# A change to a kernel

A Trainium2 kernel in Tile for eight cores. Each change is traced through the code before it is run; then its result is given, and at the end why.

## The inputs

From the reference program:

~~~python
D_MODEL = 1024
BATCH = 1
SEQ = 512
DEPTH = 1
MIX_WIDTH = 512
RG_BLOCKS = 8
RG_BLOCK = MIX_WIDTH // RG_BLOCKS
RG_C = 8.0
CONV_WIDTH = 4
SB_HEADS = 8
SB_HEAD_DIM = MIX_WIDTH // SB_HEADS
Q_BLOCK = 128
HG_HEADS = 4
HG_KEY_DIM = MIX_WIDTH // HG_HEADS
HG_VAL_DIM = MIX_WIDTH // HG_HEADS
HG_CHUNK = 64
D_FF = 4 * D_MODEL
N_BRANCH = 3
N_NORMS = 4
EPS = 1e-6
LB_FLOOR = 1e-30
IN_WIDTHS = (MIX_WIDTH,) * 8 + (D_MODEL,) * 3
D_IN = 8 * MIX_WIDTH + 3 * D_MODEL
kernel_name = "hybrid_rglru_stickbreak_hgrn2_trunk"
_drawn_inputs = setup_float32
def setup_float32(seed: int = 0) -> dict:
    key = jax.random.key(0)
    ks = jax.random.split(key, 20)
    f32 = jnp.float32
    nrm = lambda k, s: jax.random.normal(k, s, f32)
    x = nrm(ks[0], (BATCH, SEQ, D_MODEL))
    ln_gains = 1.0 + 0.02 * nrm(ks[1], (DEPTH, N_NORMS, D_MODEL))
    w_in = nrm(ks[2], (DEPTH, D_MODEL, D_IN)) * D_MODEL ** -0.5
    conv_w = nrm(ks[3], (DEPTH, CONV_WIDTH, MIX_WIDTH)) * CONV_WIDTH ** -0.5
    conv_b = 0.01 * nrm(ks[4], (DEPTH, MIX_WIDTH))
    rg_w_a = nrm(ks[5], (DEPTH, RG_BLOCKS, RG_BLOCK, RG_BLOCK)) * RG_BLOCK ** -0.5
    rg_b_a = 0.01 * nrm(ks[6], (DEPTH, MIX_WIDTH))
    rg_w_x = nrm(ks[7], (DEPTH, RG_BLOCKS, RG_BLOCK, RG_BLOCK)) * RG_BLOCK ** -0.5
    rg_b_x = 0.01 * nrm(ks[8], (DEPTH, MIX_WIDTH))
    u = jax.random.uniform(ks[9], (DEPTH, MIX_WIDTH), f32, minval=0.9, maxval=0.999)
    p = u ** (1.0 / RG_C)
    rg_lambda = jnp.log(p) - jnp.log1p(-p)
    lb_logits = 0.1 * nrm(ks[10], (DEPTH, MIX_WIDTH))
    hgrn_norm = 1.0 + 0.02 * nrm(ks[11], (DEPTH, HG_VAL_DIM))
    w_branch = nrm(ks[12], (DEPTH, N_BRANCH, MIX_WIDTH, D_MODEL)) * MIX_WIDTH ** -0.5
    w_out = nrm(ks[13], (DEPTH, D_MODEL, D_MODEL)) * D_MODEL ** -0.5
    w_up = nrm(ks[14], (DEPTH, D_MODEL, D_FF)) * D_MODEL ** -0.5
    w_down = nrm(ks[15], (DEPTH, D_FF, D_MODEL)) * D_FF ** -0.5
    return {"x": x, "ln_gains": ln_gains, "w_in": w_in, "conv_w": conv_w, "conv_b": conv_b,
            "rg_w_a": rg_w_a, "rg_b_a": rg_b_a, "rg_w_x": rg_w_x, "rg_b_x": rg_b_x,
            "rg_lambda": rg_lambda, "lb_logits": lb_logits, "hgrn_norm": hgrn_norm,
            "w_branch": w_branch, "w_out": w_out, "w_up": w_up, "w_down": w_down}
def setup_float32(seed=0):
    import zlib
    import numpy as np
    out = dict(_drawn_inputs(seed))
    spreads = {}
    factors = {}
    for name, (base, spread) in spreads.items():
        noise = np.random.default_rng([zlib.crc32(name.encode()), seed]).standard_normal(out[name].shape)
        drawn = base * np.exp(spread * noise) if base else spread * noise
        out[name] = __import__('jax').numpy.asarray(drawn.astype(out[name].dtype))
    for name, factor in factors.items():
        out[name] = (out[name] * factor).astype(out[name].dtype)
    return out
def setup_inputs():
    return {k: jnp.asarray(v).astype(jnp.bfloat16) for k, v in setup_float32(0).items()}
~~~

## The kernel

This version passes the check below.

~~~python
import math
from concourse import mybir
import concourse.bass as bass
from concourse.masks import make_identity
from concourse.libnrt import PhysicalAddress, logical_to_physical_core_id
from concourse.kernels.custom_comms.operand import get_peer_info
bf = mybir.dt.bfloat16
f32 = mybir.dt.float32
AF = mybir.ActivationFunctionType
ALU = mybir.AluOpType
G8 = [list(range(8))]
ALLC = ("core_a", "core_b", "hbm")
def input_shard_spec():
    return {
        "w_up": (None, None, ALLC),
        "w_down": (None, ALLC, None),
        "conv_w": (None, None, ALLC),
        "conv_b": (None, ALLC),
        "rg_w_a": (None, ALLC, None, None),
        "rg_w_x": (None, ALLC, None, None),
        "rg_b_a": (None, ALLC),
        "rg_b_x": (None, ALLC),
        "rg_lambda": (None, ALLC),
        "hgrn_norm": (None, "hbm"),
    }
def kernel(tc, ins, outs):
    nc = tc.nc
    out = outs[0]
    ds = bass.ds
    V, S, P, T = nc.vector, nc.scalar, nc.gpsimd, nc.tensor
    x = ins["x"][0]
    w_in = ins["w_in"][0]
    with tc.sbuf_pool(name="sb", bufs=1) as sb, tc.psum_pool(name="ps", bufs=7) as pp, \
            tc.psum_pool(name="acc", bufs=1) as pa, \
            tc.manual_schedule(engines={mybir.EngineType.PE, mybir.EngineType.Activation, mybir.EngineType.Pool, mybir.EngineType.DVE}):
        def ps(shape, dt=f32):
            return pp.tile(shape, dt, name="bank")
        xb = [sb.tile([128, 1024], bf, name=f"xin{b}") for b in range(4)]
        lam = sb.tile([128, 1], bf, name="lam")
        g0r = sb.tile([8, 128], bf, name="g0r")
        with nc.allow_non_contiguous_dma(reason="small per-channel vectors"):
            for h in range(2):
                nc.gpsimd.dma_start(out=lam[h * 64:(h + 1) * 64, :],
                                    in_=ins["rg_lambda"][0].rearrange("(p o) -> p o", o=1))
        nc.gpsimd.dma_start(out=g0r[:], in_=ins["ln_gains"][0, 0].rearrange("(k p) -> k p", p=128))
        def xload(b):
            nc.sync.dma_start(out=xb[b][:], in_=x[b * 128:(b + 1) * 128, :])
        for b in range(4):
            xload(b)
        pid = nc.partition_id()
        win = sb.tile([128, 8, 1024], bf, name="win", tag="big16")
        head = pid // 2
        def wload(eng, c0, n, off):
            eng.dma_start(out=win[:, :, c0:c0 + n],
                          in_=w_in[:, ds(off, n)].rearrange("(k p) n -> p k n", p=128))
        cw = sb.tile([64, 4], bf, name="cw")
        cb = sb.tile([128, 1], bf, name="cb")
        bax = sb.tile([128, 2], bf, name="bax")
        hgn = sb.tile([128, 1], bf, name="hgn")
        wax = sb.tile([128, 128], bf, name="wax")
        wload(nc.sync, 0, 64, pid * 64 + 2560)
        wload(nc.sync, 64, 64, pid * 64 + 2048)
        cols = [(128, 1536), (192, None), (320, 512), (384, 1024), (448, 0), (512, 3584)]
        cols += [(576 + hc * 192 + c * 64, 4096 + c * 1024 + hc * 512) for hc in range(2) for c in range(3)]
        def col(src):
            return src.rearrange("(p o) -> p o", o=1)
        lo, hi = slice(0, 64), slice(64, 128)
        small_loads = [(cw[:], ins["conv_w"][0].rearrange("k p -> p k")), (hgn[hi, :], col(ins["hgrn_norm"][0])), (cb[lo, :], col(ins["conv_b"][0])),
                       (cb[hi, :], col(ins["conv_b"][0]))]
        for h in (lo, hi):
            small_loads += [(wax[h, 0:64], ins["rg_w_a"][0, 0]), (wax[h, 64:128], ins["rg_w_x"][0, 0])]
        for h in (lo, hi):
            small_loads += [(bax[h, 0:1], col(ins["rg_b_a"][0])), (bax[h, 1:2], col(ins["rg_b_x"][0]))]
        with nc.allow_non_contiguous_dma(reason="small per-channel vectors"):
            for (c0, off), (dst, src) in zip(cols, small_loads):
                if off is None:
                    wload(nc.sync, c0, 128, head * 128 + 3072)
                else:
                    wload(nc.sync, c0, 64, pid * 64 + off)
                nc.sync.dma_start(out=dst, in_=src)
        wb = sb.tile([128, 3, 4, 1024], bf, name="wb", tag="big24")
        wo = sb.tile([128, 8, 1024], bf, name="wo")
        xo = sb.tile([128, 512], bf, name="xo")
        gb = sb.tile([128, 2, 512], bf, name="gb")
        g3 = sb.tile([128, 256], bf, name="g3")
        def wbload(br):
            nc.sync.dma_start(out=wb[:, br], in_=ins["w_branch"][0, br].rearrange("(j p) n -> p j n", p=128))
        wbload(0)
        wbload(1)
        wbload(2)
        for h in range(2):
            nc.sync.dma_start(out=xo[h * 64:(h + 1) * 64, :], in_=x[ds(pid * 64, 64), h * 512:(h + 1) * 512])
            nc.sync.dma_start(out=gb[h * 64:(h + 1) * 64],
                              in_=ins["ln_gains"][0, 1:3, h * 512:(h + 1) * 512][None].to_broadcast([64, 2, 512]))
        for q in range(4):
            nc.sync.dma_start(out=g3[q * 32:(q + 1) * 32],
                              in_=ins["ln_gains"][0, 3:4, q * 256:(q + 1) * 256].to_broadcast([32, 256]))
        def woload(h):
            nc.sync.dma_start(out=wo[:, :, h * 512:(h + 1) * 512],
                              in_=ins["w_out"][0].rearrange("(k p) n -> p k n", p=128)[:, :, h * 512:(h + 1) * 512])
        woload(0)
        zerom = sb.tile([128, 512], bf, name="zerom")
        V.memset(zerom[:], 0.0)
        nhalf = sb.tile([128, 1], f32, name="nhalf")
        V.memset(nhalf[:], -0.5)
        euler = sb.tile([128, 1], f32, name="euler")
        V.memset(euler[:], math.exp(-1.0))
        ident = sb.tile([128, 128], bf, name="ident")
        make_identity(nc, ident[:])
        negm = sb.tile([128, 128], bf, name="negm")
        P.affine_select(out=negm[:], in_=zerom[:, 0:128], pattern=[[-1, 128]], compare_op=ALU.is_gt, fill=-1e30,
                        base=0, channel_multiplier=1)
        onesm = sb.tile([128, 128], bf, name="onesm")
        V.memset(onesm[:], 1.0)
        masks = sb.tile([128, 6, 32], bf, name="masks")
        V.memset(masks[0:32, 1:6, :], 0.0)
        A3 = sb.tile([128, 4, 128], bf, name="A3")
        V.memset(A3[:], 0.0)
        epst = sb.tile([128, 1], f32, name="epst")
        V.memset(epst[:], 1e-6)
        warm = ps([128, 512])
        for _ in range(10):
            T.matmul(warm[:], zerom[:, 0:128], zerom[:], start=True, stop=True)
        dsg = sb.tile([128, 1], f32, name="dsg")
        S.activation(out=dsg[:], in_=onesm[:, 0:1], func=AF.Ln)
        hT = sb.tile([128, 8, 512], bf, name="hT", tag="big8")
        fqps = ps([128, 512])
        vi = sb.tile([128, 4, 192], bf, name="vi")
        invs, tps = {}, {}
        g0f = sb.tile([128, 8], f32, name="g0f")
        g0p = ps([128, 8], bf)
        T.transpose(g0p[:], g0r[:], ident[0:8, 0:8])
        lamf = sb.tile([128, 1], f32, name="lamf")
        la = sb.tile([128, 1], f32, name="la")
        NA = 2
        def square(b):
            junk = sb.tile([128, 1024], bf, name="junk", bufs=2)
            ssq = sb.tile([128, 2], f32, name=f"ssq{b}")
            inv = sb.tile([128, 1], f32, name=f"inv{b}")
            if b < 2:
                S.activation(out=junk[:, 0:512], in_=xb[b][:, 0:512], func=AF.Square, accum_out=ssq[:, 0:1])
                V.scalar_tensor_tensor(out=junk[:, 512:1024], in0=xb[b][:, 512:1024], scalar=1.0,
                                       in1=xb[b][:, 512:1024], op0=ALU.mult, op1=ALU.mult, accum_out=ssq[:, 1:2])
                P.tensor_scalar(out=inv[:], in0=ssq[:, 0:1], scalar1=ssq[:, 1:2], scalar2=1024e-6, op0=ALU.add,
                                op1=ALU.add)
            else:
                S.activation(out=junk[:], in_=xb[b][:], func=AF.Square, accum_out=ssq[:, 0:1])
                P.tensor_scalar(out=inv[:], in0=ssq[:, 0:1], scalar1=1.0, scalar2=1024e-6, op0=ALU.mult, op1=ALU.add)
            P.tensor_tensor(out=inv[:], in0=inv[:], in1=nhalf[:], op=ALU.pow)
            invs[b] = inv
        def xscale(b):
            xs = sb.tile([128, 1024], bf, name="xs", bufs=2)
            V.tensor_scalar(out=xs[:], in0=xb[b][:], scalar1=invs[b][:], scalar2=None, op0=ALU.mult)
            tp = [ps([128, NA, 128], bf), ps([128, 8 - NA, 128], bf)]
            for k in range(8):
                T.transpose(tp[0][:, k, :] if k < NA else tp[1][:, k - NA, :], xs[:, k * 128:(k + 1) * 128], ident[:])
            tps[b] = tp
        def evac(b):
            t = slice(b * 128, (b + 1) * 128)
            for k in range(NA):
                S.activation(out=hT[:, k, t], in_=tps[b][0][:, k, :], func=AF.Copy, scale=g0f[:, k:k + 1])
            V.tensor_tensor(out=hT[:, NA:8, t], in0=tps[b][1][:],
                            in1=g0f[:, NA:8, None].to_broadcast([128, 8 - NA, 128]), op=ALU.mult)
        def fq(b):
            t = slice(b * 128, (b + 1) * 128)
            for k in range(8):
                T.matmul(fqps[:, t], win[:, k, 0:128], hT[:, k, t], start=(k == 0), stop=(k == 7))
        def vv(b):
            t = slice(b * 128, (b + 1) * 128)
            for k in range(8):
                T.matmul(vps[b // 2][:, b % 2, :], hT[:, k, t], win[:, k, 128:320], start=(k == 0), stop=(k == 7))
        def proj(c0):
            p_ = ps([128, 512])
            for k in range(8):
                T.matmul(p_[:], win[:, k, c0:c0 + 128], hT[:, k, :], start=(k == 0), stop=(k == 7))
            return p_
        square(0)
        square(1)
        square(2)
        xscale(0)
        V.tensor_scalar(out=g0f[:], in0=g0p[:], scalar1=32.0, scalar2=None, op0=ALU.mult)
        xscale(1)
        evac(0)
        S.activation(out=la[:], in_=lam[:], func=AF.Abs)
        P.tensor_tensor(out=la[:], in0=euler[:], in1=la[:], op=ALU.pow)
        square(3)
        fq(0)
        xscale(2)
        evac(1)
        S.activation(out=la[:], in_=la[:], func=AF.Ln, bias=1.0)
        S.activation(out=dsg[:], in_=zerom[:, 0:1], func=AF.Sigmoid)
        fq(1)
        xscale(3)
        evac(2)
        evac(3)
        V.tensor_copy(out=lamf[:], in_=lam[:])
        gsc = sb.tile([128, 1], f32, name="gsc")
        V.memset(gsc[0:64, :], 1.0)
        V.tensor_copy(out=gsc[64:128, :], in_=hgn[64:128, :])
        xr = sb.tile([128, 515], bf, name="xr")
        V.memset(xr[:, 0:3], 0.0)
        cwf = sb.tile([64, 4], f32, name="cwf")
        V.tensor_copy(out=cwf[:], in_=cw[:])
        dg = sb.tile([64, 4, 64], bf, name="dg")
        for k in range(4):
            V.tensor_scalar(out=dg[:, k, :], in0=ident[0:64, 0:64], scalar1=cwf[:, k:k + 1], scalar2=None,
                            op0=ALU.mult)
        pair = sb.tile([128, 128], f32, name="pair")
        quad = sb.tile([128, 128], f32, name="quad")
        for t_, w in ((pair, 64), (quad, 32)):
            for o in range(0, 128, w):
                V.tensor_copy(out=t_[o:o + w].rearrange("p (a b) -> p a b", b=w),
                              in_=ident[o:o + w, None, o:o + w].to_broadcast([w, 128 // w, w]))
        vps = [ps([128, 2, 192])]
        vv(0)
        fq(2)
        vv(1)
        fq(3)
        P.tensor_copy(out=masks[0:32, 0, :], in_=ident[0:32, 0:32])
        for i in range(5):
            m = 1 << i
            v = masks[0:32, 1 + i, :].rearrange("p (n two m) -> p n two m", two=2, m=m)[:, :, 1, :]
            o = onesm[0:32, 0:32].rearrange("p (n two m) -> p n two m", two=2, m=m)[:, :, 1, :]
            n = 32 // (2 * m)
            P.affine_select(out=v, in_=o, pattern=[[-2 * m, n], [0, m]], compare_op=ALU.is_ge, fill=0.0,
                            base=0, channel_multiplier=1)
            P.affine_select(out=v, in_=v, pattern=[[2 * m, n], [0, m]], compare_op=ALU.is_gt, fill=0.0,
                            base=m, channel_multiplier=-1)
        for q in range(1, 4):
            P.tensor_copy(out=masks[q * 32:(q + 1) * 32], in_=masks[0:32])
        sf = sb.tile([128, 512], f32, name="sf")[lo]
        S.activation(out=sf, in_=fqps[lo, :], func=AF.Sigmoid)
        kk = sb.tile([128, 512], bf, name="kk")[lo]
        S.activation(out=kk, in_=fqps[lo, :], func=AF.Sigmoid, scale=-1.0)
        sq = sb.tile([128, 512], bf, name="sq")
        S.activation(out=sq[hi, :], in_=fqps[hi, :], func=AF.Sigmoid)
        Es = {1: sb.tile([128, 512], f32, name="E1")[lo]}
        V.tensor_scalar(out=Es[1][:], in0=sf, scalar1=1e-30, scalar2=None, op0=ALU.add)
        for m in (1, 2, 4, 8, 16, 32, 64):
            Es[2 * m] = sb.tile([128, 256 // m], f32, name=f"E{2 * m}")[lo]
            Ev = Es[m][:].rearrange("p (n two) -> p n two", two=2)
            V.tensor_tensor(out=Es[2 * m][:], in0=Ev[:, :, 0], in1=Ev[:, :, 1], op=ALU.mult)
        qq = sb.tile([128, 512], bf, name="qq")[lo]
        V.tensor_tensor(out=qq, in0=fqps[hi, :], in1=sq[hi, :], op=ALU.mult)
        Qr = sb.tile([128, 512], f32, name="Qr")[lo]
        V.tensor_tensor(out=Qr, in0=qq, in1=Es[1][:], op=ALU.mult)
        Kr = sb.tile([128, 512], f32, name="Kr")[lo]
        P.tensor_copy(out=Kr, in_=kk)
        qkps = proj(320)
        rgps = proj(448)
        Lt = {}
        def level(m):
            L = sb.tile([128, 512], bf, name=f"L{m}")[lo]
            Lt[m] = L
            Lv = L[:].rearrange("p (n two m) -> p n two m", two=2, m=m)
            Qv = Qr[:].rearrange("p (n two m) -> p n two m", two=2, m=m)
            Kv = Kr[:].rearrange("p (n two m) -> p n two m", two=2, m=m)
            P.tensor_copy(out=Lv[:, :, 0, :], in_=Kv[:, :, 0, :])
            V.tensor_copy(out=Lv[:, :, 1, :], in_=Qv[:, :, 1, :])
            if m < 256:
                n = 512 // (2 * m)
                Ev = Es[m][:].rearrange("p (n two) -> p n two", two=2)
                V.tensor_tensor(out=Qv[:, :, 1, :], in0=Qv[:, :, 1, :],
                                in1=Ev[:, :, 0:1].to_broadcast([64, n, m]), op=ALU.mult)
                P.tensor_tensor(out=Kv[:, :, 0, :], in0=Kv[:, :, 0, :],
                                                    in1=Ev[:, :, 1:2].to_broadcast([64, n, m]), op=ALU.mult)
        ya = sb.tile([64, 1, 512], bf, name="ya")
        oo = sb.tile([128, 1, 512], bf, name="oo")
        ybo = sb.tile([128, 1, 512], bf, name="ybo")
        gt = sb.tile([128, 8, 192], bf, name="gt")
        gr = sb.tile([128, 8, 192], bf, name="gr")
        yar = sb.tile([64, 8, 1, 64], bf, name="yar")
        oor = sb.tile([128, 8, 1, 64], bf, name="oor")
        ybor = sb.tile([128, 8, 1, 64], bf, name="ybor")
        coll = tc.collective(replica_groups=G8, shared_outs=[gr[:], yar[:], oor[:], ybor[:]], sems=4, stream="a")
        cc = coll.__enter__()
        def a2a(i, dst, src, pat="R p c S f -> S p R c f"):
            inc = cc.remote_dma_broadcast_einops(dst[:], src, remote_sem=cc.sems[i], rearrange=pat)
            cc.wait_inc(cc.sems[i], inc, acquire=[dst[:]])
        gps = {}
        def gate(i):
            gp = ps([128, 2, 192])
            for si in range(2):
                t0 = (2 * i + si) * 64
                for k in range(8):
                    for hc in range(2):
                        T.matmul(gp[hc * 64:(hc + 1) * 64, si, :], hT[:, k, t0:t0 + 64],
                                 win[:, k, 576 + hc * 192:768 + hc * 192], start=(k == 0), stop=(k == 7))
            gps[i] = gp
        def gate_out(i, eng=P):
            tg = sb.tile([128, 2, 192], f32, name="tg", bufs=2)
            S.activation(out=tg[:], in_=gps[i][:], func=AF.Tanh, scale=0.5)
            eng.tensor_scalar(out=gt[:, 2 * i:2 * i + 2, :], in0=tg[:], scalar1=0.5, scalar2=0.5, op0=ALU.mult,
                              op1=ALU.add)
        qT = sb.tile([64, 512], bf, name="qT")
        kT = sb.tile([64, 512], bf, name="kT")
        S.activation(out=qT[:], in_=qkps[0:64, :], func=AF.Copy, scale=0.125)
        S.copy(out=kT[:], in_=qkps[64:128, :])
        chunks = [(512, [(3, 0)]), (512, [(2, 0), (0, 384)]), (256, [(1, 0)])]
        wts = {}
        prs = {tb: sb.tile([128, 128 * (tb + 1) + 1], bf, name=f"pr{tb}") for tb in range(4)}
        for tb in range(4):
            V.memset(prs[tb][:, 128 * (tb + 1):], 1.0)
        def attn_z(ci):
            w, parts = chunks[ci]
            zp = ps([128, w])
            for tb, off in parts:
                n = 128 * (tb + 1)
                T.matmul(zp[:, off:off + n], qT[:, tb * 128:(tb + 1) * 128], kT[:, 0:n], start=True, stop=True,
                         skip_group_check=True)
                T.matmul(zp[:, off + n - 128:off + n], ident[:], negm[:], start=False, stop=True,
                         skip_group_check=True)
            return zp
        def attn_sig(ci, zp):
            w, parts = chunks[ci]
            keep = sb.tile([128, w], f32, name=f"keep{ci}", tag=f"keep{ci}")
            S.activation(out=keep[:], in_=zp[:], func=AF.Sigmoid, scale=-1.0)
            sz = sb.tile([128, w], bf, name=f"sz{ci}")
            S.activation(out=sz[:], in_=zp[:], func=AF.Sigmoid)
            return keep, sz
        def attn_w(ci, keep, sz):
            for tb, off in chunks[ci][1]:
                n = 128 * (tb + 1)
                kv = keep[:, off:off + n][:, ::-1]
                V.tensor_tensor_scan(out=prs[tb][:, 0:n][:, ::-1], data0=kv, data1=kv, initial=1.0,
                                     op0=ALU.mult, op1=ALU.min)
                wt = sb.tile([128, n], bf, name=f"wt{tb}")
                V.tensor_tensor(out=wt[:], in0=sz[:, off:off + n], in1=prs[tb][:, 1:n + 1], op=ALU.mult)
                wts[tb] = wt
        z0 = attn_z(0)
        z1 = attn_z(1)
        z2 = attn_z(2)
        level(1)
        cbf = sb.tile([128, 1], f32, name="cbf")
        V.tensor_copy(out=cbf[:], in_=cb[:])
        lm = sb.tile([128, 1], f32, name="lm")
        V.tensor_scalar(out=lm[:], in0=lamf[:], scalar1=-1.0, scalar2=0.0, op0=ALU.mult, op1=ALU.max)
        cneg = sb.tile([128, 1], f32, name="cneg")
        V.tensor_scalar(out=cneg[:], in0=lm[:], scalar1=la[:], scalar2=-8.0, op0=ALU.add, op1=ALU.mult)
        S.activation(out=xr[:, 3:515], in_=rgps[:], func=AF.Copy, scale=gsc[:])
        sg = sb.tile([128, 512], bf, name="sg")
        S.activation(out=sg[64:128, :], in_=rgps[64:128, :], func=AF.Sigmoid)
        level(2)
        sz0 = attn_sig(0, z0)
        cps = ps([128, 256])
        for k in range(4):
            for h in range(2):
                T.matmul(cps[h * 64:(h + 1) * 64, :], dg[:, k, :], xr[0:64, h * 256 + k:h * 256 + k + 256],
                         start=(k == 0), stop=(k == 3))
        xc = sb.tile([128, 256], bf, name="xc")
        S.activation(out=xc[:], in_=cps[:], func=AF.Identity, bias=cbf[:])
        level(4)
        baxf = sb.tile([128, 2], f32, name="baxf")
        V.tensor_copy(out=baxf[:], in_=bax[:])
        level(8)
        gate(0)
        rps = ps([128, 2, 256])
        for h in range(2):
            hs = slice(h * 64, (h + 1) * 64)
            for i in range(2):
                T.matmul(rps[hs, i, :], wax[hs, i * 64:(i + 1) * 64], xc[hs, :], start=True, stop=True)
        vps.append(ps([128, 2, 192]))
        vv(2)
        vv(3)
        sz1 = attn_sig(1, z1)
        def small(sc, i, lt, rt):
            for tb in range(4):
                for q in range(4):
                    t = slice(tb * 128 + q * 32, tb * 128 + q * 32 + 32)
                    T.matmul(sc[q * 32:(q + 1) * 32, i, tb, :], lt[:, t], rt[:, t], start=True, stop=True,
                             tile_position=(0, q * 32), skip_group_check=True)
        Am = sb.tile([128, 6, 4, 32], bf, name="Am")
        def masked(sc, i0, n):
            V.tensor_tensor(out=Am[:, i0:i0 + n], in0=sc[:],
                            in1=masks[:, i0:i0 + n, None, :].to_broadcast([128, n, 4, 32]), op=ALU.mult)
        sca = ps([128, 4, 4, 32])
        small(sca, 0, kk, qq)
        for i in range(3):
            small(sca, 1 + i, Lt[1 << i], Lt[1 << i])
        level(16)
        scb = ps([128, 2, 4, 32])
        small(scb, 0, Lt[8], Lt[8])
        small(scb, 1, Lt[16], Lt[16])
        attn_w(0, *sz0)
        level(32)
        masked(sca, 0, 4)
        ri = sb.tile([128, 2, 256], f32, name="ri", tag="sf")
        for i in range(2):
            S.activation(out=ri[:, i, :], in_=rps[:, i, :], func=AF.Sigmoid, bias=baxf[:, i:i + 1])
        gate_out(0)
        sz2 = attn_sig(2, z2)
        level(64)
        level(128)
        level(256)
        th = sb.tile([128, 256], f32, name="th")
        S.activation(out=th[:], in_=ri[:, 0, :], func=AF.Tanh, scale=cneg[:])
        a = sb.tile([128, 256], f32, name="a")
        S.activation(out=a[:], in_=ri[:, 0, :], func=AF.Exp, scale=cneg[:])
        ix = sb.tile([128, 256], f32, name="ix")
        a2 = sb.tile([128, 256], f32, name="a2")
        S.activation(out=a2[:], in_=a[:], func=AF.Square)
        P.tensor_tensor(out=ix[:], in0=ri[:, 1, :], in1=xc[:], op=ALU.mult)
        for i in range(2):
            S.copy(out=vi[:, 2 * i:2 * i + 2, :], in_=vps[i][:])
        gate(1)
        gate(2)
        V.scalar_tensor_tensor(out=a2[:], in0=a2[:], scalar=1.0, in1=th[:], op0=ALU.add, op1=ALU.mult)
        V.tensor_scalar(out=a2[:], in0=a2[:], scalar1=-1.0, scalar2=0.0, op0=ALU.mult, op1=ALU.max)
        masked(scb, 4, 2)
        A2 = sb.tile([128, 2, 4, 32], bf, name="A2")
        P.tensor_tensor(out=A2[:], in0=Am[:, 0:2], in1=Am[:, 2:4], op=ALU.add)
        P.tensor_tensor(out=A2[:], in0=A2[:], in1=Am[:, 4:6], op=ALU.add)
        for q in range(4):
            qs = slice(q * 32, q * 32 + 32)
            P.tensor_tensor(out=A3[qs, :, qs], in0=A2[qs, 0], in1=A2[qs, 1], op=ALU.add)
        attn_w(1, *sz1)
        attn_w(2, *sz2)
        sc67 = ps([128, 4, 96])
        for tb in range(4):
            t0 = tb * 128
            T.matmul(sc67[0:64, tb, 32:96], Lt[64][:, t0:t0 + 64], Lt[64][:, t0 + 64:t0 + 128], start=True, stop=True,
                     skip_group_check=True)
            for j in range(2):
                T.matmul(sc67[j * 64:j * 64 + 32, tb, 0:32], Lt[32][:, t0 + j * 64:t0 + j * 64 + 32],
                         Lt[32][:, t0 + j * 64 + 32:t0 + j * 64 + 64], start=True, stop=True,
                         tile_position=(0, j * 64), skip_group_check=True)
        sc8 = ps([128, 2, 128])
        for j in range(2):
            T.matmul(sc8[:, j, :], Lt[128][:, 2 * j * 128:(2 * j + 1) * 128],
                     Lt[128][:, (2 * j + 1) * 128:(2 * j + 2) * 128], start=True, stop=True)
        sc9 = ps([128, 2, 256])
        for j in range(2):
            T.matmul(sc9[:, j, :], Lt[256][:, j * 128:(j + 1) * 128], Lt[256][:, 256:512], start=True, stop=True)
        gate_out(1)
        mu = sb.tile([128, 256], f32, name="mu")
        sqn = sb.tile([128, 256], f32, name="sqn")
        S.activation(out=sqn[:], in_=a2[:], func=AF.Sqrt)
        S.activation(out=dsg[:], in_=zerom[:, 0:1], func=AF.Tanh)
        S.copy(out=A3[0:64, :, 64:128], in_=sc67[0:64, :, 32:96])
        for j in range(2):
            S.copy(out=A3[j * 64:j * 64 + 32, :, j * 64 + 32:j * 64 + 64], in_=sc67[j * 64:j * 64 + 32, :, 0:32])
        A6 = sb.tile([128, 256], bf, name="A6")
        S.copy(out=A6[:], in_=sc8[:].rearrange("p b t -> p (b t)"))
        A7 = sb.tile([128, 512], bf, name="A7")
        S.copy(out=A7[:], in_=sc9[:].rearrange("p b t -> p (b t)"))
        P.tensor_tensor(out=mu[:], in0=sqn[:], in1=ix[:], op=ALU.mult)
        P.tensor_tensor(out=ybo[hi, 0, :], in0=xr[64:128, 3:515], in1=sg[64:128, :], op=ALU.mult)
        gate_out(2)
        wT = sb.tile([128, 10, 128], bf, name="wT")
        order = [(3, s) for s in range(4)] + [(2, s) for s in range(3)] + [(0, 0)] + [(1, s) for s in range(2)]
        where = {p: i for i, p in enumerate(order)}
        def attn_t(lo, hi, eng):
            wtp = ps([128, hi - lo, 128], bf)
            for i in range(lo, hi):
                tb, s_ = order[i]
                T.transpose(wtp[:, i - lo, :], wts[tb][:, s_ * 128:(s_ + 1) * 128], ident[:])
            eng(out=wT[:, lo:hi, :], in_=wtp[:])
        attn_t(0, 4, S.copy)
        gate(3)
        gate_out(3)
        attn_t(4, 10, V.tensor_copy)
        ops = pa.tile([128, 512], f32, name="ops")
        def av(A, col, sblk, tblk, start=False):
            T.matmul(ops[:, tblk * 128:(tblk + 1) * 128], vi[:, sblk, 64:192], A[:, col:col + 128],
                     start=start, stop=True, skip_group_check=True)
        for b in range(4):
            av(A3[:, b, :], 0, b, b, start=(b == 0))
        av(A6, 0, 0, 1)
        av(A6, 128, 2, 3)
        for j in range(2):
            for tb in range(2):
                av(A7, j * 256 + tb * 128, j, 2 + tb)
        V.tensor_copy(out=mu[0:64, 0:1], in_=ix[0:64, 0:1])
        hs0 = sb.tile([128, 256], f32, name="hs0")
        V.tensor_tensor_scan(out=hs0[0:64, :], data0=a[0:64, :], data1=mu[0:64, :], initial=0.0, op0=ALU.mult,
                             op1=ALU.add)
        car = sb.tile([128, 1], f32, name="car")
        V.tensor_copy(out=car[64:128, :], in_=hs0[0:64, 255:256])
        S.copy(out=oo[:, 0, :], in_=ops[:])
        a2a(3, oor, oo[:].rearrange("p c (s f) -> p c s f", s=8))
        for i, cp in ((1, S.copy), (0, V.tensor_copy)):
            ybp = ps([128, 256])
            for tb in (2 * i + 1, 2 * i):
                for s_ in range(tb + 1):
                    T.matmul(ybp[:, (tb % 2) * 128:(tb % 2) * 128 + 128], vi[:, s_, 0:128], wT[:, where[(tb, s_)], :],
                             start=(s_ == 0), stop=(s_ == tb))
            cp(out=ybo[lo, 0, i * 256:(i + 1) * 256], in_=ybp[lo, :])
        S.copy(out=ya[:, 0, 0:256], in_=hs0[0:64, :])
        V.tensor_tensor_scan(out=ya[:, 0, 256:512], data0=a[64:128, :], data1=mu[64:128, :], initial=car[64:128, :],
                             op0=ALU.mult, op1=ALU.add)
        a2a(1, ybor, ybo[:].rearrange("p c (s f) -> p c s f", s=8))
        a2a(2, yar, ya[:].rearrange("p c (s f) -> p c s f", s=8))
        a2a(0, gr, gt[:], "R p S f -> S p R f")
        coll.__exit__(None, None, None)
        wu = sb.tile([128, 8, 512], bf, name="wu")
        wd = sb.tile([128, 4, 1024], bf, name="wd")
        S.activation(out=dsg[:], in_=epst[:], func=AF.Sqrt)
        S.copy(out=wo[0:64, 0, 512:513], in_=ya[:, 0, 511:512])
        S.copy(out=wu[0:64, 0, 0:1], in_=ya[:, 0, 511:512])
        woload(1)
        nc.sync.dma_start(out=wu[:], in_=ins["w_up"][0].rearrange("(k p) n -> p k n", p=128))
        warm = ps([128, 512])
        for _ in range(9):
            T.matmul(warm[:], zerom[:, 0:128], zerom[:], start=True, stop=True)
        st = sb.tile([128, 3], f32, name="st")
        def jk(w=512):
            t_ = sb.tile([128, 512], bf, name="jk", tag="junk", bufs=2)
            return t_[:, 0:w]
        yKb = sb.tile([128, 4, 64], bf, name="yKb")
        yKg = sb.tile([128, 4, 64], bf, name="yKg")
        yKa = sb.tile([128, 4, 64], bf, name="yKa")
        def regroup(k_, r_, engs):
            rv = r_.rearrange("p (j two) c f -> p two (j c) f", two=2)
            engs[0](out=k_[lo], in_=rv[:, 0])
            engs[1](out=k_[hi], in_=rv[:, 1])
        osum = sb.tile([128, 4, 64], f32, name="osum")
        orv = oor[:].rearrange("p (j two) c f -> p two (j c) f", two=2)
        V.tensor_tensor(out=osum[:], in0=orv[:, 0], in1=orv[:, 1], op=ALU.add)
        regroup(yKb, ybor[lo], (V.tensor_copy, V.tensor_copy))
        osq = sb.tile([128, 4, 64], bf, name="osq")
        V.tensor_tensor(out=osq[:], in0=osum[:], in1=osum[:], op=ALU.mult)
        rin = sb.tile([128, 2], f32, name="rin")
        regroup(yKa, yar[:], (S.copy, S.copy))
        regroup(yKg, ybor[hi], (V.tensor_copy, V.tensor_copy))
        def prod(tag, a_, b_):
            t_ = sb.tile([128, 512], f32, name=f"pr_{tag}", tag=tag)
            P.tensor_tensor(out=t_[:], in0=a_, in1=b_, op=ALU.mult)
            return t_
        g12 = prod("Qr", gb[:, 0], gb[:, 1])
        xg2 = prod("Kr", xo[:], gb[:, 1])
        def gview(c):
            return gr[:, :, c * 64:(c + 1) * 64]
        def branch(br, src, mid=None):
            bp = ps([128, 8, 64])
            for j in range(4):
                if mid and j == 1:
                    mid()
                for h in range(2):
                    T.matmul(bp[h * 64:(h + 1) * 64].rearrange("p r f -> p (r f)"), src[:, j, :],
                             wb[:, br, j, h * 512:(h + 1) * 512], start=(j == 0), stop=(j == 3))
            return bp
        nps = ps([128, 2])
        def head_sums():
            for j in range(2):
                for h in range(2):
                    T.matmul(nps[h * 64:(h + 1) * 64, j:j + 1], osq[:, 2 * j + h, :], onesm[:, 0:1],
                             start=True, stop=True)
        bpb = branch(1, yKb, head_sums)
        S.activation(out=rin[:], in_=nps[:], func=AF.Sqrt, scale=1.0 / 128, bias=epst[:])
        V.reciprocal(out=rin[:], in_=rin[:])
        rhi = sb.tile([128, 2], bf, name="rhi")
        rlo = sb.tile([128, 2], bf, name="rlo")
        V.tensor_copy(out=rhi[:], in_=rin[:])
        V.tensor_tensor(out=rlo[:], in0=rin[:], in1=rhi[:], op=ALU.subtract)
        og = sb.tile([128, 4, 64], f32, name="og")
        V.tensor_tensor(out=og[:], in0=osum[:], in1=yKg[:], op=ALU.mult)
        rbp = ps([128, 4, 64])
        def rb():
            for j in range(2):
                for n, r_ in enumerate((rhi, rlo)):
                    for h in range(2):
                        T.matmul(rbp[h * 64:(h + 1) * 64, 2 * j:2 * j + 2, :].rearrange("p a f -> p (a f)"),
                                 r_[:, j:j + 1].to_broadcast([128, 64]), ident[:], start=(n == 0), stop=(n == 1))
        bpa = branch(0, yKa, rb)
        mT = sb.tile([128, 4, 128], bf, name="mT")
        mtps = [ps([128, 2, 128]) for _ in range(2)]
        gb_ = [sb.tile([128, 8, 64], bf, name=f"gbr{c}", tag=f"L{1 << c}") for c in range(3)]
        def mul(c, i, src):
            rs = slice(i * 4, i * 4 + 4)
            V.tensor_tensor(out=gb_[c][:, rs], in0=src, in1=gview(c)[:, rs], op=ALU.mult)
        def tr(c, i):
            for k in range(2):
                for h in range(2):
                    T.matmul(mtps[i][h * 64:(h + 1) * 64, k, :], gb_[c][:, i * 4 + 2 * k + h, :], ident[:],
                             start=(c == 1 and k == 0), stop=True, skip_group_check=True)
        mul(1, 0, bpb[:, 0:4])
        tr(1, 0)
        yc = sb.tile([128, 4, 64], bf, name="yc")
        V.tensor_tensor(out=yc[:], in0=og[:], in1=rbp[:], op=ALU.mult)
        mul(1, 1, bpb[:, 4:8])
        for i in range(2):
            mul(0, i, bpa[:, i * 4:i * 4 + 4])
        bpc = [ps([128, 4, 64]) for _ in range(2)]
        for i in range(2):
            for j in range(4):
                for h in range(2):
                    T.matmul(bpc[i][h * 64:(h + 1) * 64].rearrange("p r f -> p (r f)"), yc[:, j, :],
                             wb[:, 2, j, h * 512 + i * 256:h * 512 + i * 256 + 256], start=(j == 0), stop=(j == 3))
            mul(2, i, bpc[i][:])
            if i == 0:
                tr(1, 1)
        tr(0, 0)
        tr(2, 0)
        tr(0, 1)
        tr(2, 1)
        S.copy(out=mT[:, 0:2, :], in_=mtps[0][:])
        V.tensor_copy(out=mT[:, 2:4, :], in_=mtps[1][:])
        splits = [slice(0, 192), slice(192, 384), slice(384, 512)]
        o12 = sb.tile([128, 512], f32, name="o12", tag="E1")
        o_ps = []
        for cs in splits:
            o_ps.append(ps([128, cs.stop - cs.start]))
        for ch in range(2):
          for cs, op_ in zip(splits, o_ps):
            for cc_ in (2 * ch, 2 * ch + 1):
                for hc in range(2):
                    for h in range(2):
                        T.matmul(op_[h * 64:(h + 1) * 64, :], mT[:, cc_, hc * 64:(hc + 1) * 64],
                                 wo[:, hc * 4 + cc_, h * 512 + cs.start:h * 512 + cs.stop],
                                 start=(cc_ == 0 and hc == 0), stop=(cc_ == 3 and hc == 1))
        for i, cs in enumerate(splits):
            S.activation(out=jk(cs.stop - cs.start), in_=o_ps[i][:], func=AF.Square, accum_out=st[:, i:i + 1])
            V.tensor_tensor(out=o12[:, cs], in0=o_ps[i][:], in1=g12[:, cs], op=ALU.mult)
        warm = ps([128, 512])
        def keep_warm(n, b_=None):
            for _ in range(n):
                T.matmul((b_ or warm)[:], zerom[:, 0:128], zerom[:], start=True, stop=True)
        stp = ps([128, 1])
        for i in range(3):
            T.matmul(stp[:], pair[:], st[:, i:i + 1], start=(i == 0), stop=(i == 2))
        keep_warm(4)
        r1 = sb.tile([128, 1], f32, name="r1")
        S.activation(out=r1[:], in_=stp[:], func=AF.Sqrt, scale=1.0 / 1024, bias=epst[:])
        V.reciprocal(out=r1[:], in_=r1[:])
        xh = sb.tile([128, 512], bf, name="xh")
        kcs = [(0, 1), (1, 2), (2, 4)]
        h2T = [sb.tile([128, 2, c1 - c0, 64], bf, name=f"h2T{c0}") for c0, c1 in kcs]
        ha = [sb.tile([128, 8, 2 * (c1 - c0), 64], bf, name=f"ha{c0}") for c0, c1 in kcs]
        with tc.collective(replica_groups=G8, shared_outs=[t_[:] for t_ in ha], sems=3, stream="b") as cc:
            for i, (c0, c1) in enumerate(kcs):
                cs = slice(c0 * 128, c1 * 128)
                V.scalar_tensor_tensor(out=xh[:, cs], in0=o12[:, cs], scalar=r1[:], in1=xg2[:, cs], op0=ALU.mult,
                                       op1=ALU.add)
                tp = ps([128, c1 - c0, 2, 64], bf)
                for c in range(c0, c1):
                    T.transpose(tp[:, c - c0].rearrange("p h f -> p (h f)"), xh[:, c * 128:(c + 1) * 128], ident[:])
                S.copy(out=h2T[i][:].rearrange("p h c f -> p c h f"), in_=tp[:])
                inc = cc.remote_dma_broadcast_einops(ha[i][:], h2T[i][:].rearrange("p h c f -> p (h c) f"),
                                                     remote_sem=cc.sems[i], repeat="R p k f -> S p R k f")
                cc.wait_inc(cc.sems[i], inc, acquire=[ha[i][:]])
        keep_warm(4)
        og1 = sb.tile([128, 512], f32, name="og1", tag="keep0")
        x1 = sb.tile([128, 512], f32, name="x1", tag="keep1")
        for i, cs in enumerate(splits):
            V.tensor_tensor(out=og1[:, cs], in0=o_ps[i][:], in1=gb[:, 0, cs], op=ALU.mult)
        V.scalar_tensor_tensor(out=x1[:], in0=og1[:], scalar=r1[:], in1=xo[:], op0=ALU.mult, op1=ALU.add)
        n2 = sb.tile([128, 1], f32, name="n2")
        S.activation(out=jk(), in_=x1[:], func=AF.Square, accum_out=n2[:])
        S.copy(out=wd[:, 0, 0:1], in_=x1[:, 0:1])
        nc.sync.dma_start(out=wd[:], in_=ins["w_down"][0].rearrange("(k p) n -> p k n", p=128))
        u = sb.tile([128, 4, 512], bf, name="u")
        ups = [ps([128, 512]) for _ in range(4)]
        def up(i):
            c0, c1 = kcs[i]
            for c in range(4):
                for j in range(2 * (c1 - c0)):
                    k = (j // (c1 - c0)) * 4 + c0 + j % (c1 - c0)
                    T.matmul(ups[c][:].rearrange("p (r f) -> p r f", r=8), wu[:, k, c * 128:(c + 1) * 128],
                             ha[i][:, :, j, :], start=(i == 0 and j == 0), stop=(c1 == 4 and j == 2 * (c1 - c0) - 1))
        up(0)
        up(1)
        n2p = ps([128, 1])
        T.matmul(n2p[:], pair[:], n2[:], start=True, stop=True)
        r2s = sb.tile([128, 1], f32, name="r2s")
        V.tensor_scalar(out=r2s[:], in0=n2p[:], scalar1=1.0 / 1024, scalar2=1e-6, op0=ALU.mult, op1=ALU.add)
        V.reciprocal(out=r2s[:], in_=r2s[:])
        up(2)
        for c in range(4):
            rl = sb.tile([128, 512], bf, name="rl", bufs=2)
            S.activation(out=rl[:], in_=ups[c][:], func=AF.Relu)
            V.tensor_tensor(out=u[:, c, :], in0=rl[:], in1=rl[:], op=ALU.mult)
        x1q = [sb.tile([128, 256], f32, name=f"x1q{i}") for i in range(2)]
        r2q = [sb.tile([128, 1], f32, name=f"r2q{i}") for i in range(2)]
        for hf in range(2):
            for q in range(4):
                P.tensor_copy(out=r2q[hf][q * 32:(q + 1) * 32, :],
                              in_=r2s[(q // 2) * 64 + hf * 32:(q // 2) * 64 + hf * 32 + 32, :])
                P.tensor_copy(out=x1q[hf][q * 32:(q + 1) * 32, :],
                              in_=x1[(q // 2) * 64 + hf * 32:(q // 2) * 64 + hf * 32 + 32,
                                     (q % 2) * 256:(q % 2) * 256 + 256])
        dd_ = sb.tile([128, 2, 8, 256], bf, name="dd", tag="big8")
        dd = [dd_[:, 0]]
        dd1 = [dd_[:, 1].rearrange("p r f -> p (r f)")[:, i * 1024:(i + 1) * 1024].rearrange("p (r f) -> p r f", r=8)
               for i in range(2)]
        dr_ = sb.tile([128, 2, 8, 256], bf, name="dr", tag="big16")
        dr = [dr_[:, 0]]
        dr1 = [dr_[:, 1].rearrange("p r f -> p (r f)")[:, i * 1024:(i + 1) * 1024].rearrange("p (r f) -> p r f", r=8)
               for i in range(2)]
        yo = [sb.tile([128, 256], bf, name=f"yo{i}") for i in range(2)]
        yall_ = sb.tile([128, 2, 8, 256], bf, name="yall", tag="big24")
        yall = [yall_[:, i] for i in range(2)]
        V.memset(yall_[:], 0.0)
        with tc.collective(replica_groups=G8, shared_outs=[dr_[:], yall_[:]], sems=5, stream="c") as cc:
            def send(i, rows, dst, src):
                inc = cc.remote_dma_broadcast_einops(dst[rows], src[rows], remote_sem=cc.sems[i],
                                                     rearrange="R p S f -> S p R f")
                cc.wait_inc(cc.sems[i], inc, acquire=[dst[rows]])
            for grp in ((0, 1), (2,), (3,)):
                dps = {s2: ps([128, 2, 256]) for s2 in grp}
                for c in range(4):
                    for s2 in grp:
                        for si in range(2):
                            t0 = (s2 * 2 + si) * 64
                            for q in range(4):
                                T.matmul(dps[s2][q * 32:(q + 1) * 32, si, :], u[:, c, t0:t0 + 32],
                                         wd[:, c, q * 256:(q + 1) * 256], start=(c == 0 and si == 0),
                                         stop=(c == 3), tile_position=(0, q * 32), skip_group_check=True)
                for s2 in grp:
                    (V.tensor_copy if s2 % 2 else S.copy)(out=dd[0][:, 2 * s2:2 * s2 + 2, :], in_=dps[s2][:])
            send(0, slice(0, 128), dr[0], dd[0])
            halves = (slice(0, 64), slice(64, 128))
            wdv = [wd[:, c, :].rearrange("p (a q n f) -> p n q a f", a=2, q=2, n=2) for c in range(4)]
            for pp_ in range(2):
                for g in range(4):
                    dp = [ps([128, 2, 128]) for _ in range(2)]
                    for c in range(4):
                        for hi in range(2):
                            t0 = (2 * g + hi) * 64 + 32
                            for q in range(2):
                                T.matmul(dp[hi][hi * 64 + q * 32:hi * 64 + (q + 1) * 32], u[:, c, t0:t0 + 32],
                                         wdv[c][:, pp_, q], start=(c == 0),
                                         stop=(c == 3), tile_position=(0, hi * 64 + q * 32))
                    for hi, cp in enumerate((S.copy, V.tensor_copy)):
                        for a in range(2):
                            cp(out=dd1[pp_][halves[a], 2 * g + hi, :], in_=dp[hi][halves[hi], a, :])
                send(1 + pp_, slice(0, 128), dr1[pp_], dd1[pp_])
            s3 = [sb.tile([128, 1 + hf], f32, name=f"s3{hf}") for hf in range(2)]
            yt = [sb.tile([128, 256], f32, name=f"yt{hf}") for hf in range(2)]
            def reduce(src, w):
                mp = ps([128, w])
                for r in range(8):
                    T.matmul(mp[:], ident[:], src[:, r, :], start=(r == 0), stop=(r == 7))
                return mp
            def squares(hf, pc, mp):
                w = mp.shape[1]
                cs = slice(pc * w, (pc + 1) * w)
                S.activation(out=jk(w), in_=mp[:], func=AF.Square, scale=r2q[hf][:], accum_out=s3[hf][:, pc:pc + 1])
                V.scalar_tensor_tensor(out=yt[hf][:, cs], in0=mp[:], scalar=r2q[hf][:], in1=g3[:, cs],
                                       op0=ALU.mult, op1=ALU.mult)
            def gather(hf):
                for arm in tc.SwitchCoreId([mybir.EngineType.Pool], n=256):
                    rank = arm.logical % 8
                    node = arm.node_id_4
                    root = PhysicalAddress.from_phys(logical_to_physical_core_id(arm.logical - rank, node), node_id=node)
                    peer = get_peer_info(arm.pa, root)
                    cc.remote_dma(yall[hf][:, rank, :], yo[hf][:], remote_sem=cc.sems[3 + hf], pid=root.pnc,
                                  routing_id=root.rid, dma_engine_mask=peer.peer_dma_mask)
                    if rank == 0:
                        inc = 0
                        for r in range(8):
                            src = PhysicalAddress.from_phys(logical_to_physical_core_id(arm.logical + r, node),
                                                            node_id=node)
                            inc += get_peer_info(src, root).peer_dma_mask.bit_count()
                        cc.wait_inc(cc.sems[3 + hf], inc, acquire=[yall[hf]])
            def norm(hf):
                p3 = ps([128, 1])
                for pc in range(1 + hf):
                    T.matmul(p3[:], quad[:], s3[hf][:, pc:pc + 1], start=(pc == 0), stop=(pc == hf))
                r3 = sb.tile([128, 1], f32, name=f"r3{hf}")
                S.activation(out=r3[:], in_=p3[:], func=AF.Sqrt, scale=1.0 / 1024, bias=epst[:])
                V.reciprocal(out=r3[:], in_=r3[:])
                V.scalar_tensor_tensor(out=yo[hf][:], in0=yt[hf][:], scalar=r3[:], in1=x1q[hf][:], op0=ALU.mult,
                                       op1=ALU.add)
                gather(hf)
            mp0 = reduce(dr[0], 256)
            squares(0, 0, mp0)
            mp1 = reduce(dr1[0], 128)
            norm(0)
            squares(1, 0, mp1)
            mp2 = reduce(dr1[1], 128)
            squares(1, 1, mp2)
            norm(1)
        for hf in range(2):
            for q in range(4):
                (nc.sync if q % 2 else nc.scalar).dma_start(
                    out=out[0].rearrange("(r h f) (q c) -> h q f r c", r=8, h=2, q=4)[hf, q],
                    in_=yall[hf][q * 32:(q + 1) * 32])
~~~

## The check

Each version is built for the chip and then run in the instruction-level simulator with its race detector on. The run must end, and the outputs must be finite and agree with the reference within bounds. A version can fail by a data race, a semaphore race, a deadlock, NaN or inf, wrong values, a read of memory that it has not written, or a refusal by the build. The simulator fills memory that was never written with NaN and refuses most reads of bytes that still belong to an earlier tile. Tile gives a tile its slot at its first write; tiles of one tag take their slots in the order in which the code first writes them, while other ready work may be reordered; a deadlock over slots is found when the kernel is built.

## Change 1, to the kernel above

~~~diff
--- before.py
+++ after.py
@@ -93,7 +93,7 @@
             nc.sync.dma_start(out=gb[h * 64:(h + 1) * 64],
                               in_=ins["ln_gains"][0, 1:3, h * 512:(h + 1) * 512][None].to_broadcast([64, 2, 512]))
         for q in range(4):
-            nc.sync.dma_start(out=g3[q * 32:(q + 1) * 32],
+            nc.sync.dma_start(out=g3[:].rearrange("(f q) c -> q f c", q=4)[q],
                               in_=ins["ln_gains"][0, 3:4, q * 256:(q + 1) * 256].to_broadcast([32, 256]))
         def woload(h):
             nc.sync.dma_start(out=wo[:, :, h * 512:(h + 1) * 512],
@@ -207,10 +207,18 @@
                             op0=ALU.mult)
         pair = sb.tile([128, 128], f32, name="pair")
         quad = sb.tile([128, 128], f32, name="quad")
-        for t_, w in ((pair, 64), (quad, 32)):
+        perm = sb.tile([128, 128], bf, name="perm")
+        q4 = sb.tile([128, 32], f32, name="q4")
+        for t_, w in ((pair, 64),):
             for o in range(0, 128, w):
                 V.tensor_copy(out=t_[o:o + w].rearrange("p (a b) -> p a b", b=w),
                               in_=ident[o:o + w, None, o:o + w].to_broadcast([w, 128 // w, w]))
+        tokr = sb.tile([128, 2, 128], f32, name="tokr")
+        V.tensor_copy(out=tokr[:].rearrange("p h (f q) -> p (h f) q", q=4),
+                      in_=pair[:, 0:64, None].to_broadcast([128, 64, 4]))
+        V.tensor_reduce(out=q4[:], in_=ident[:].rearrange("p (f q) -> p f q", q=4), axis=mybir.AxisListType.X, op=ALU.add)
+        V.tensor_copy(out=quad[:].rearrange("p (f q) -> p f q", q=4), in_=q4[:, :, None].to_broadcast([128, 32, 4]))
+        V.tensor_copy(out=perm[:].rearrange("p (f q) -> p f q", q=4), in_=ident[:].rearrange("p (q f) -> p f q", q=4))
         vps = [ps([128, 2, 192])]
         vv(0)
         fq(2)
@@ -659,25 +667,25 @@
                              ha[i][:, :, j, :], start=(i == 0 and j == 0), stop=(c1 == 4 and j == 2 * (c1 - c0) - 1))
         up(0)
         up(1)
-        n2p = ps([128, 1])
-        T.matmul(n2p[:], pair[:], n2[:], start=True, stop=True)
-        r2s = sb.tile([128, 1], f32, name="r2s")
+        n2p = ps([128, 2])
+        for hf in range(2):
+            T.matmul(n2p[:, hf:hf + 1], tokr[:, hf, :], n2[:],
+                     start=True, stop=True)
+        r2s = sb.tile([128, 2], f32, name="r2s")
         V.tensor_scalar(out=r2s[:], in0=n2p[:], scalar1=1.0 / 1024, scalar2=1e-6, op0=ALU.mult, op1=ALU.add)
         V.reciprocal(out=r2s[:], in_=r2s[:])
+        r2q = [r2s[:, hf:hf + 1] for hf in range(2)]
         up(2)
         for c in range(4):
             rl = sb.tile([128, 512], bf, name="rl", bufs=2)
             S.activation(out=rl[:], in_=ups[c][:], func=AF.Relu)
             V.tensor_tensor(out=u[:, c, :], in0=rl[:], in1=rl[:], op=ALU.mult)
         x1q = [sb.tile([128, 256], f32, name=f"x1q{i}") for i in range(2)]
-        r2q = [sb.tile([128, 1], f32, name=f"r2q{i}") for i in range(2)]
         for hf in range(2):
             for q in range(4):
-                P.tensor_copy(out=r2q[hf][q * 32:(q + 1) * 32, :],
-                              in_=r2s[(q // 2) * 64 + hf * 32:(q // 2) * 64 + hf * 32 + 32, :])
-                P.tensor_copy(out=x1q[hf][q * 32:(q + 1) * 32, :],
-                              in_=x1[(q // 2) * 64 + hf * 32:(q // 2) * 64 + hf * 32 + 32,
-                                     (q % 2) * 256:(q % 2) * 256 + 256])
+                t0, c0 = (q // 2) * 64 + hf * 32, (q % 2) * 256
+                nc.sync.dma_start(out=x1q[hf][:].rearrange("(f q) c -> q f c", q=4)[q],
+                                  in_=x1[t0:t0 + 32, c0:c0 + 256])
         dd_ = sb.tile([128, 2, 8, 256], bf, name="dd", tag="big8")
         dd = [dd_[:, 0]]
         dd1 = [dd_[:, 1].rearrange("p r f -> p (r f)")[:, i * 1024:(i + 1) * 1024].rearrange("p (r f) -> p r f", r=8)
@@ -729,13 +737,13 @@
             def reduce(src, w):
                 mp = ps([128, w])
                 for r in range(8):
-                    T.matmul(mp[:], ident[:], src[:, r, :], start=(r == 0), stop=(r == 7))
+                    T.matmul(mp[:], perm[:], src[:, r, :], start=(r == 0), stop=(r == 7))
                 return mp
             def squares(hf, pc, mp):
                 w = mp.shape[1]
                 cs = slice(pc * w, (pc + 1) * w)
-                S.activation(out=jk(w), in_=mp[:], func=AF.Square, scale=r2q[hf][:], accum_out=s3[hf][:, pc:pc + 1])
-                V.scalar_tensor_tensor(out=yt[hf][:, cs], in0=mp[:], scalar=r2q[hf][:], in1=g3[:, cs],
+                S.activation(out=jk(w), in_=mp[:], func=AF.Square, scale=r2q[hf], accum_out=s3[hf][:, pc:pc + 1])
+                V.scalar_tensor_tensor(out=yt[hf][:, cs], in0=mp[:], scalar=r2q[hf], in1=g3[:, cs],
                                        op0=ALU.mult, op1=ALU.mult)
             def gather(hf):
                 for arm in tc.SwitchCoreId([mybir.EngineType.Pool], n=256):
@@ -770,8 +778,7 @@
             mp2 = reduce(dr1[1], 128)
             squares(1, 1, mp2)
             norm(1)
+        ov = out[0].rearrange("t d -> (t d)").rearrange("(r h p c) -> h p r c", r=8, h=2, c=256)
         for hf in range(2):
-            for q in range(4):
-                (nc.sync if q % 2 else nc.scalar).dma_start(
-                    out=out[0].rearrange("(r h f) (q c) -> h q f r c", r=8, h=2, q=4)[hf, q],
-                    in_=yall[hf][q * 32:(q + 1) * 32])
+            for i, eng in enumerate((nc.sync, nc.scalar)):
+                eng.dma_start(out=ov[hf, :, 4 * i:4 * i + 4], in_=yall[hf][:, 4 * i:4 * i + 4])
~~~

### Trace

1. The hunks in order.
- `g3` load: the destination becomes partitions q, q+4, … of `g3` [128,256] bf16.
- Constants: new `perm` [128,128] bf16, `q4` [128,32] f32, `tokr` [128,2,128] f32. `quad` gets new contents; `pair` keeps its loop.
- `n2p` becomes [128,2] (one PSUM bank) and is filled by two matmuls. `r2s` becomes [128,2], and `r2q` becomes two column slices of it.
- `x1q` is filled by eight SP DMAs instead of Pool copies; the Pool copies of `r2q` go.
- `reduce` multiplies by `perm` instead of `ident`; `squares` takes `r2q[hf]` without `[:]`.
- Output: four DMAs of 128 partitions replace eight of 32.
- No semaphore, pool tag or collective argument is edited.

2. Intent of the row order. Before, row p = q*32+f held quarter q of token f. After, p = f*4+q. Every per-row operand after `reduce` must therefore use the new order: `g3`, `r2q`, `x1q`, `quad` and the output. Each is tested below.

3. `perm`. `perm[:]...(f q)` receives `ident[:]...(q f) -> p f q`, so perm[k, f*4+q] = ident[k, q*32+f]. A matmul gives out[m] = sum over k of perm[k,m]*src[k].
- m=0 takes row 0; m=1 (f=0,q=1) takes row 32.
- m=66 (f=16,q=2) takes row 80; m=127 takes row 127.

It remains a 0/1 selection, so sums over r = 0..7 are unchanged. Both operands are bf16 in SBUF and the output is fp32 PSUM.

4. Do both halves of the sources use q*32+f? For `dr[0]`, `dps[s2][q * 32:(q + 1) * 32, si, :]` uses `wd` columns q*256, so yes. For `dr1`, `wdv` splits a column as (a q n f), giving column a*512 + q*256 + n*128 + f. `dd1[pp_][halves[a], ...]` takes `dp[hi][halves[hi], a, :]`, so the row is a*64 + q*32 + token. With quarter 2a+q that row is quarter*32 + token, the same layout. `perm` fits both.

5. `quad`. `q4[p,f]` sums `ident[p, 4f..4f+3]`, which is 1 exactly when p//4 = f. `quad[p, f*4+q]` copies it, so quad[p,m]=1 when p//4 = m//4. The matmul in `norm` then sums the four quarter rows of one token. For m=5, rows 4 to 7 contribute: token 1 in the new order. The reduce runs along the free dimension, which VectorE supports, and its output is f32, so no low-precision accumulation arises. `q4` is written in full before the `quad` copy reads it, and `ident` is written earlier by `make_identity`.

6. `tokr`. The view `p h (f q) -> p (h f) q` has h stride 128 and f stride 4 with 32 steps; 32*4=128, so the merge is regular and gives [128,64,4]. `pair[p,c]` is 1 when p%64 = c%64, from the loop over o = 0 and 64 that immediately precedes it. So tokr[p,hf,m]=1 when p%64 = hf*32 + m//4. These are consecutive VectorE operations with a read after a write. The Trainium skill's VectorE page warns that the per-operation DRAIN does not make that safe, but Tile tracks the tile accesses and emits the needed wait. No `tile_critical` encloses them.

7. `n2p`. `x1` has row h*64+token, h being the column half, and `n2` holds that row's sum of squares. Column hf at m sums rows hf*32+m//4 and 64+hf*32+m//4.
- hf=0, m=0: rows 0 and 64.
- hf=0, m=70: rows 17 and 81.
- hf=1, m=127: rows 63 and 127.

These are the full-token sums in the new row order. Question: does the second `start=True` damage column 0 in the same bank? The PSUM page of the Trainium skill says that the first-matmul flag clears written-bits and not data. Column 0 is a one-matmul group already finished, and nothing adds to it later. It stays intact.

8. `r2s` reads [128,2] from PSUM on VectorE, one PSUM input, and reciprocal works in SBUF. `r2q[hf]` is `r2s[:, hf:hf+1]`, an AP [128,1] f32, legal both as the `scale` pointer operand on ScalarE and as `scalar` on VectorE. The bare name is right because it is already an AP, while `x1q[hf][:]` in `norm` is still a tile being sliced. Nothing still refers to the removed `r2q` tiles.

9. `x1q` DMA. The destination is `x1q[hf][:].rearrange("(f q) c -> q f c", q=4)[q]`: after the index, the leading dimension is f, 32 entries stepping 4 partitions from q, then 256 contiguous elements. The source `x1[t0:t0 + 32, c0:c0 + 256]` has the same [32,256] shape and is f32, so no cast is asked of HWDGE.
- q=0, hf=0: source rows 0..31, columns 0..255, to partitions 0,4,…,124.
- q=2, hf=1: t0=96, c0=0, to partitions 2,6,…,126.
- q=3, hf=1: t0=96, c0=256, to partitions 3,…,127.

Quarter q is half q//2 and sub-block q%2, so the values match. The four DMAs cover all 128 partitions.

10. Is a partition step of 4 legal? The DMA page of the Trainium skill warns against a non-leading dimension that steps partitions, because the DGE takes the partition from dim 0. Here, after `[q]`, the stepping dimension is dim 0 itself. The SBUF rule that dim 0 steps exactly one row is stated for compute engines, and every compute read of `x1q` and `g3` takes whole rows. Whether the builder imposes something further on such a view is not printed; the form that remains is a plain two-dimensional pattern.

11. Ordering of the new DMAs. `x1` is written by VectorE before `n2`; the SP DMA reads it and Tile makes SP wait. `norm` reads `x1q[hf][:]`, which depends on all four partial writes, so full completion counts are awaited. `x1` sits in tag "keep1" with no later tile of that tag, so its slot is not retaken. SP carries the `wd` load before and only output DMAs after; none feeds `x1` through a DMA that must follow. No slot cycle appears.

12. `g3`: partition f*4+q receives gains q*256..q*256+255, bf16 to bf16, broadcast source, destination [32,256]. `squares` reads `g3[:, cs]` with cs 0:256 for hf=0 and 0:128, 128:256 for hf=1; the quarter agrees.

13. Output. `out[0]` flattens to 524288 = 8*2*128*256, so p = 128. The address is r*65536 + h*32768 + p*256 + c. With p=f*4+q this equals token (r*64+h*32+f)*1024 + q*256 + c. `ov[hf, :, 0:4]` and `ov[hf, :, 4:8]` are [128,4,256], matching `yall[hf][:, 4i:4i+4]`. The two engines write disjoint r, together all of 0..7. Both read `yall[hf]` after the same acquire and memset as before, so no wait was lost.

14. Space. New bytes per partition: perm 256, q4 128, tokr 1024, plus a few for `r2s`, less the `r2q` tiles: about 1.4 KiB. The larger tiles (`win` 16384, `wb` 24576, `wo` 16384, `hT`, `xin`, `wu`, `wd`, `ha` 8192 each, L tiles 9216, and the rest) come to roughly 205 KB against about 208 KiB. After growth about 207 KB is used, some 6 KB free. PSUM still takes one `n2p` bank. Space closes.

15. Neighbours and names. Pool loses sixteen copies and gains nothing; its next work is the collective's sends, which do not read `x1q`. New `t0, c0` at top level are not read by the later helpers. `q4`, `perm`, `tokr` and `ov` clash with nothing.

16. Weighing. All five row-ordered operands agree on f*4+q, and no unordered access or unwritten read was found. The riskiest new access is the stride-4-partition DMA into `x1q` and `g3`; it closes because `[q]` leaves the partition step in dim 0 and the reader waits for all four. Residual risk is a builder refusal of that view or of the `tensor_reduce` arguments. The forecast is a pass.

Verdict before the run: it passes the check (chance of passing: 86 in 100).

### Result

The version passed the check.

## Why change 1 passed

A near version read memory that it had not written, or went out of bounds:

~~~text
concourse.bass_interp.WorkerFailure: Worker process crashed during simulation: 1 (exit code 1), 2 (exit code 1), 3 (exit code 1), 4 (exit code 1), 5 (exit code 1), 6 (exit code 1), 7 (exit code 1), 8 (exit code 1)
Worker 1 raised ValueError: g3_161: access pattern [[1024, 32], [1, 1024]] at element offset 0, with 2-byte elements, spans bytes [0, 2048) of each partition, counted from the tensor's first byte there, but the tensor's bytes there are [0, 512). On trn2 a run past the end does not wrap into the next partition: it lands on whatever is allocated after the tensor in the same one. Keep the access inside the tensor, or allocate one tensor that covers the whole range
[cut]
~~~

From that version to this one:

~~~diff
--- before.py
+++ after.py
@@ -93,6 +93,7 @@
             nc.sync.dma_start(out=gb[h * 64:(h + 1) * 64],
                               in_=ins["ln_gains"][0, 1:3, h * 512:(h + 1) * 512][None].to_broadcast([64, 2, 512]))
-        nc.sync.dma_start(out=g3[:].rearrange("(f q) c -> f q c", q=4),
-                          in_=ins["ln_gains"][0, 3].rearrange("(q c) -> q c", q=4)[None].to_broadcast([32, 4, 256]))
+        for q in range(4):
+            nc.sync.dma_start(out=g3[:].rearrange("(f q) c -> q f c", q=4)[q],
+                              in_=ins["ln_gains"][0, 3:4, q * 256:(q + 1) * 256].to_broadcast([32, 256]))
         def woload(h):
             nc.sync.dma_start(out=wo[:, :, h * 512:(h + 1) * 512],
@@ -682,7 +683,8 @@
         x1q = [sb.tile([128, 256], f32, name=f"x1q{i}") for i in range(2)]
         for hf in range(2):
-            for a in range(2):
-                nc.sync.dma_start(out=x1q[hf][:].rearrange("(f a b) c -> a f b c", a=2, b=2)[a],
-                                  in_=x1[a * 64 + hf * 32:a * 64 + hf * 32 + 32, :].rearrange("f (b c) -> f b c", b=2))
+            for q in range(4):
+                t0, c0 = (q // 2) * 64 + hf * 32, (q % 2) * 256
+                nc.sync.dma_start(out=x1q[hf][:].rearrange("(f q) c -> q f c", q=4)[q],
+                                  in_=x1[t0:t0 + 32, c0:c0 + 256])
         dd_ = sb.tile([128, 2, 8, 256], bf, name="dd", tag="big8")
         dd = [dd_[:, 0]]
~~~

It holds because every new strided SBUF access keeps its partition step in dim 0. The likeliest break was the row order f*4+q on the SBUF side of the `g3` and `x1q` DMAs. `g3[:].rearrange("(f q) c -> q f c", q=4)[q]` drops q by indexing, leaving 32 partitions four apart in dim 0 and 256 contiguous elements; the `x1q` line does the same.

The near version kept q as a later dim: `rearrange("(f q) c -> f q c", q=4)`. One q step is one row of 256 elements, so q and c merge into the 1024-element run of the message, `[[1024, 32], [1, 1024]]`. At 2 bytes that is 2048 bytes of a 512-byte row. Its `x1q` view `a f b c` steps a partition in b too: 512 four-byte elements, 2048 bytes against 1024, likely refused as well, not run.

The rule: the message says that a run past the end stays in the same partition, and the DMA page that step 10 cites says that the partition comes from dim 0 alone.

The values agree because `perm`, `tokr`, `quad`, `g3`, `x1q` and the flat view `ov` all use f*4+q. The wait on the `x1q` DMAs before `norm` is Tile's.

On a chip. No chip run of this version is shown, and a pass in the simulator leaves that open.

The trace in hindsight. Step 10 decided it: after `[q]` "the stepping dimension is dim 0 itself", exactly what separates this version from the near one. Steps 3 to 7, 9, 12 and 13 close the values; their sampled rows recount correctly, among them m=66 to row 80 and m=127 to rows 63 and 127. One clause of step 10 is wrong but harmless: it has every compute read of `g3` take whole rows, while `squares` with hf=1 reads 128 of the 256 columns, as step 12 says; dim 0 still steps one row there.

The pass settles two doubts left open in steps 10 and 16: the builder takes a partition step of 4 in dim 0, and accepts the `tensor_reduce` arguments. Step 14 gave an approximate total without listing every tile; a recount also comes near 205 KB before `perm`, `q4` and `tokr` add 1408 bytes, and the build confirms that it fits. Steps 6 and 11 rest on Tile's tracking of tile accesses, whose emitted waits are not printed.

To carry over. When a change interleaves rows across partitions through a DMA, write out the SBUF side as step and count after rearranging and indexing, and check that only dim 0 steps partitions and that the later dims stay within one row's bytes.
